# A change to a kernel

A Trainium2 kernel in Tile for eight cores. Each change is traced through the code before it is run; then its result is given, and at the end why.

## The inputs

From the reference program:

~~~python
D_MODEL = 1024
BATCH = 1
SEQ = 1024
DEPTH = 1
DEC_BATCH = 1
DEC_SEQ = 256
PAST_LEN = 128
GLA_HEADS = 4
GLA_DK = 64
GLA_DV = 128
GLA_GATE_RANK = 16
GLA_GATE_NORMALIZER = 16.0
GLA_CHUNK = 64
FNET_GROUPS = 4
FNET_GROUP_DIM = 128
PEER_HEADS = 8
PEER_NKEYS = 128
PEER_EXPERTS = PEER_NKEYS * PEER_NKEYS
PEER_QDIM = 256
PEER_TOPK = 16
PEER_TOKEN_BLOCK = 128
PLE_DIM = 256
LN_EPS = 1e-5
RMS_EPS = 1e-6
DEEPNORM_ALPHA = (2.0 * DEPTH) ** 0.25
DEEPNORM_BETA = (8.0 * DEPTH) ** -0.25
QK_WIDTH = GLA_HEADS * GLA_DK
V_WIDTH = GLA_HEADS * GLA_DV
F_WIDTH = FNET_GROUPS * FNET_GROUP_DIM
OFF_Q = 0
OFF_K = OFF_Q + QK_WIDTH
OFF_V = OFF_K + QK_WIDTH
OFF_R = OFF_V + V_WIDTH
OFF_AF = OFF_R + V_WIDTH
OFF_AB = OFF_AF + GLA_GATE_RANK
OFF_F = OFF_AB + GLA_GATE_RANK
IN_COLS = OFF_F + F_WIDTH
kernel_name = 'hybrid_gla_fnet_peer_encoder'
_drawn_inputs = setup_float32
def setup_float32(seed: int = 0) -> dict:
    key = jax.random.key(0)
    ks = jax.random.split(key, 27)
    f32 = jnp.float32
    nrm = lambda k, shape, scale: jax.random.normal(k, shape, f32) * scale
    d = D_MODEL
    return {
        'x_prompt': nrm(ks[0], (BATCH, SEQ, d), 1.0),
        'x_sample': nrm(ks[1], (DEC_BATCH, DEC_SEQ, d), 1.0),
        'p_prompt': nrm(ks[2], (DEPTH, BATCH, SEQ, PLE_DIM), 1.0),
        'p_sample': nrm(ks[3], (DEPTH, DEC_BATCH, DEC_SEQ, PLE_DIM), 1.0),
        'w_in': nrm(ks[4], (DEPTH, d, IN_COLS), d ** -0.5),
        'w_af2': nrm(ks[5], (DEPTH, GLA_GATE_RANK, QK_WIDTH), GLA_GATE_RANK ** -0.5),
        'b_af': nrm(ks[6], (DEPTH, QK_WIDTH), 0.1),
        'w_ab2': nrm(ks[7], (DEPTH, GLA_GATE_RANK, QK_WIDTH), GLA_GATE_RANK ** -0.5),
        'b_ab': nrm(ks[8], (DEPTH, QK_WIDTH), 0.1),
        'gla_norm_g': 1.0 + nrm(ks[9], (DEPTH, GLA_DV), 0.02),
        'w_ao': nrm(ks[10], (DEPTH, V_WIDTH, d), V_WIDTH ** -0.5),
        'w_fo': nrm(ks[11], (DEPTH, F_WIDTH, d), F_WIDTH ** -0.5),
        'w_mg': nrm(ks[12], (DEPTH, d, 2 * d), d ** -0.5),
        'b_mg': nrm(ks[13], (DEPTH, 2 * d), 0.02),
        'w_o': nrm(ks[14], (DEPTH, d, d), DEEPNORM_BETA * d ** -0.5),
        'ln1_g': 1.0 + nrm(ks[15], (DEPTH, d), 0.02),
        'ln1_b': nrm(ks[16], (DEPTH, d), 0.02),
        'w_pq': nrm(ks[17], (DEPTH, d, PEER_HEADS * PEER_QDIM), d ** -0.5),
        'peer_keys': nrm(ks[18], (DEPTH, PEER_HEADS, 2, PEER_NKEYS, PEER_QDIM // 2), (PEER_QDIM // 2) ** -0.5),
        'peer_u': nrm(ks[19], (DEPTH, PEER_EXPERTS, d), d ** -0.5),
        'peer_v': nrm(ks[20], (DEPTH, PEER_EXPERTS, d), DEEPNORM_BETA),
        'w_pg': nrm(ks[21], (DEPTH, d, d), d ** -0.5),
        'w_pe': nrm(ks[22], (DEPTH, PLE_DIM, d), DEEPNORM_BETA * PLE_DIM ** -0.5),
        'ln2_g': 1.0 + nrm(ks[23], (DEPTH, d), 0.02),
        'ln2_b': nrm(ks[24], (DEPTH, d), 0.02),
    }
def setup_float32(seed=0):
    import zlib
    import numpy as np
    out = dict(_drawn_inputs(seed))
    spreads = {}
    factors = {'b_af': 3.037,
     'b_ab': 3.08,
     'gla_norm_g': 3.555,
     'b_mg': 4.754,
     'ln2_g': 2.903,
     'ln2_b': 2.849}
    for name, (base, spread) in spreads.items():
        noise = np.random.default_rng([zlib.crc32(name.encode()), seed]).standard_normal(out[name].shape)
        drawn = base * np.exp(spread * noise) if base else spread * noise
        out[name] = jnp.asarray(drawn.astype(out[name].dtype))
    for name, factor in factors.items():
        out[name] = (out[name] * factor).astype(out[name].dtype)
    return out
def setup_inputs():
    return {k: jnp.asarray(v).astype(jnp.bfloat16) for k, v in setup_float32(0).items()}
~~~

## The kernel

This version passes the check below.

~~~python
import numpy as np
import ml_dtypes
import concourse.bass as bass
from concourse import mybir
from concourse.kernels.custom_comms.mesh import (
    tile_mesh_allgather_device,
    tile_mesh_alltoall_device,
    tile_mesh_einops_device,
    tile_mesh_reducescatter_device,
)
BF = mybir.dt.bfloat16
F32 = mybir.dt.float32
I32 = mybir.dt.int32
ACT = mybir.ActivationFunctionType
OP = mybir.AluOpType
AX = mybir.AxisListType
ALPHA = 2.0 ** 0.25
GROUPS = [list(range(8))]
OFF_Q, OFF_K, OFF_V, OFF_R, OFF_A, OFF_F = 0, 256, 512, 1024, 1536, 1568
SEGS = [(0, 1, 16, 0), (1, 1, 8, 16), (2, 1, 5, 24), (3, 1, 4, 29), (4, 1, 3, 33), (5, 3, 2, 36), (8, 8, 1, 42)]
NC_ = 50
WARM = 32
def input_shard_spec():
    c = ("core_a", "core_b", "hbm")
    return {"peer_u": (None, c, None), "peer_v": (None, c, None)}
def _consts():
    bf = ml_dtypes.bfloat16
    eye = np.eye(128)
    rev = eye[::-1]
    s = np.arange(128)[:, None]
    t = np.arange(128)[None, :]
    m0 = np.where(t >= s, 0.125, 0.0)
    m1 = np.where(t > s, 0.125, 0.0)
    c2 = np.stack([np.concatenate([eye, m0], 1), np.concatenate([rev, m1], 1)])
    cc = np.arange(128)
    ang = 2 * np.pi * np.outer(cc, cc) / 128
    dd = np.concatenate([np.cos(ang), np.sin(ang)], 1) / np.sqrt(128.0)
    iota = np.broadcast_to(np.arange(128), (128, 128))
    b4 = (np.arange(128)[:, None] // 4 == np.arange(128)[None, :] // 4) * 0.25
    cst = np.concatenate([eye, rev, dd, iota, b4], 1)
    def dft(n, half):
        k = np.arange(n)
        out = []
        for d in range(2):
            tt = np.arange(half) if d == 0 else n - 1 - np.arange(half)
            a = 2 * np.pi * ((np.outer(tt, k)) % n) / n
            if n == 1024:
                m = np.concatenate([np.cos(a[:, 0:512]), -np.sin(a[:, 0:512]), np.cos(a[:, 512:514])], 1) / np.sqrt(n)
            else:
                m = np.concatenate([np.cos(a), -np.sin(a)], 1) / np.sqrt(n)
            out.append(m)
        return np.stack(out)
    return (c2.astype(bf), cst.astype(bf), dft(1024, 512).astype(bf), dft(256, 128).astype(bf))
def kernel(tc, ins, outs):
    nc = tc.nc
    V, S, G, T, SY = nc.vector, nc.scalar, nc.gpsimd, nc.tensor, nc.sync
    mm = nc.tensor.matmul
    c2n, cstn, dpn, dsn = _consts()
    c2_d = nc.inline_tensor(c2n, "k_c2")
    cst_d = nc.inline_tensor(cstn, "k_cst")
    dp_d = nc.inline_tensor(dpn, "k_dp")
    ds_d = nc.inline_tensor(dsn, "k_ds")
    pid = nc.partition_id()
    hd = pid // 2
    dr = pid % 2
    DS = bass.ds
    from contextlib import ExitStack
    es = ExitStack()
    pool = es.enter_context(tc.tile_pool(name="pers", bufs=1))
    arena = es.enter_context(tc.tile_pool(name="arena", bufs=1))
    psp = es.enter_context(tc.psum_pool(name="ps", bufs=8))
    ET = mybir.EngineType
    es.enter_context(tc.manual_schedule(engines={ET.PE, ET.SP, ET.Activation}))
    KB = 1024
    def ps(shape=None, dt=F32):
        return psp.tile(shape or [128, 512], dt, tag="ps", name="ps")
    def sb(p, shape, dt, name):
        return p.tile(shape, dt, name=name, tag=name)
    def nbytes(shape, dt):
        n = 1
        for d_ in shape[1:]:
            n *= d_
        return n * mybir.dt.size(dt)
    def at(off, shape, dt, name, bufs=1):
        return arena.tile(shape, dt, name=name, tag=name, bufs=bufs, offset=int(off * KB))
    class Bump:
        def __init__(self, lo, hi):
            self.cur, self.hi = int(lo * KB), int(hi * KB)
        def __call__(self, shape, dt, name, bufs=1):
            n = (nbytes(shape, dt) + 31) // 32 * 32
            t = arena.tile(shape, dt, name=name, tag=name, bufs=bufs, offset=self.cur)
            self.cur += n * bufs
            assert self.cur <= self.hi, (name, self.cur, self.hi)
            return t
    c2 = sb(pool, [128, 256], BF, "c2")
    cst = sb(pool, [128, 768], BF, "cst")
    dmk = sb(pool, [128, 2], F32, "dmk")
    wrm = sb(pool, [128, 128], BF, "wrm")
    V.memset(wrm[:], 0.0)
    def x_load(b):
        xb = at(58, [128, 1024], BF, "xb", bufs=10)
        if b < 8:
            src = ins["x_prompt"][0, DS(dr * ((7 - 2 * b) * 128) + b * 128, 128), :]
        else:
            src = ins["x_sample"][0, DS(dr * ((1 - 2 * (b - 8)) * 128) + (b - 8) * 128, 128), :]
        SY.dma_start(out=xb[:], in_=src)
        return xb
    xbs = [x_load(0)]
    SY.dma_start(out=c2[:], in_=c2_d[DS(dr, 1), :, :].rearrange("o p f -> (o p) f"))
    dm_n = np.zeros((2, 128, 2), np.float32)
    for d in range(2):
        for q in range(4):
            dm_n[d, 32 * q:32 * q + 16, 0] = 1 - d
            dm_n[d, 32 * q + 16:32 * q + 32, 0] = d
        dm_n[d, :, 1] = d
    dm_d = nc.inline_tensor(dm_n, "k_dm")
    permd, mask = c2[:, 0:128], c2[:, 128:256]
    ident, rev, dftd, iota = cst[:, 0:128], cst[:, 128:256], cst[:, 256:512], cst[:, 512:640]
    b4_sb = cst[:, 640:768]
    identf = sb(pool, [128, 128], F32, "identf")
    iotai = sb(pool, [128, 128], I32, "iotai")
    ones = sb(pool, [128, 1], F32, "ones")
    G.memset(ones[:], 1.0)
    onesb = sb(pool, [128, 128], BF, "onesb")
    G.memset(onesb[:], 1.0)
    onesk = sb(pool, [128, 128], BF, "onesk")
    G.memset(onesk[:], 1.0 / 1024)
    epsr = sb(pool, [128, 1], F32, "epsr")
    G.memset(epsr[:], 1e-6)
    epsl = sb(pool, [128, 1], F32, "epsl")
    G.memset(epsl[:], 1e-5 / (ALPHA * ALPHA))
    esc = sb(pool, [128, 1], F32, "esc")
    G.memset(esc[0:64, :], 1.0 / 16)
    G.memset(esc[64:128, :], -1.0 / 16)
    stg = sb(pool, [21, 128], BF, "stg")
    col = sb(pool, [128, 21], F32, "col")
    hbmg = sb(pool, [128, 2], F32, "hbmg")
    hglag = sb(pool, [128, 1], F32, "hglag")
    nbias = sb(pool, [128, 1], F32, "nbias")
    def column_params():
        stp = ps([128, 64], BF)
        T.transpose(stp[:, 0:21], stg[:, :], ident[0:21, 0:21])
        V.tensor_copy(out=col[:], in_=stp[:, 0:21])
        V.tensor_scalar_mul(hbmg[:], col[:, 0:2], 0.5)
        V.tensor_scalar_mul(hglag[:], col[:, 18:19], 0.5)
        V.tensor_sub(nbias[:], col[:, 19:20], col[:, 20:21])
        V.scalar_tensor_tensor(out=nbias[:], in0=nbias[:], scalar=dmk[:, 1:2], in1=col[:, 19:20], op0=OP.mult, op1=OP.subtract)
    rab = Bump(114, 143)
    xTo = rab([128, 8, 160], BF, "xTo")
    xaP = rab([128, 1024], BF, "xaP")
    xaS = rab([32, 1024], BF, "xaS")
    orP = rab([128, 8, 128], BF, "orP")
    orS = rab([32, 8, 128], BF, "orS")
    fr = rab([128, 8, 160], BF, "fr")
    osP = rab([128, 8, 128], BF, "osP")
    osS = rab([32, 8, 128], BF, "osS")
    fs = rab([128, 8, 160], BF, "fs")
    rab.cur += 4096
    keysT = rab([128, 16, 128], BF, "keysT")
    pT = rab([128, 2, 160], BF, "pT")
    ppP = at(47, [128, 256], BF, "ppP")
    ppS = at(47.5, [32, 256], BF, "ppS")
    cp_rr = [0]
    def evac(out, in_):
        cp_rr[0] ^= 1
        if cp_rr[0]:
            V.tensor_copy(out=out, in_=in_)
        else:
            S.copy(out=out, in_=in_)
    ra = Bump(187, 202)
    xT = at(143, [128, 8, 1280], BF, "xT")
    wr = ins["w_in"][0, :, :].rearrange("(k p) c -> p k c", p=128)
    wqk = ra([128, 8, 128], BF, "wqk")
    wva = ra([128, 8, 160], BF, "wva")
    wf = ra([128, 8, 128], BF, "wf")
    wg2 = ra([128, 128], BF, "wg2")
    dfs = ra([128, 512], BF, "dfs")
    vt = ra([128, 10, 128], BF, "vt")
    ktok = ra([128, 10, 64], BF, "ktok")
    r54 = Bump(74, 88.5)
    fT = r54([128, 640], BF, "fT")
    Y = r54([128, 5, 256], BF, "Y")
    aT = r54([128, 1280], BF, "aT")
    wmgc = r54([128, 8, 256], BF, "wmgc")
    dfp = at(98, [128, 4, 1026], BF, "dfp")
    rs32 = Bump(32, 47)
    sp = rs32([128, 1280], F32, "sp")
    Ef = rs32([128, 1280], F32, "Ef")
    B = rs32([128, 10, 128], F32, "B")
    Bf = B[:].rearrange("p c t -> p (c t)")
    GRP = ((0, 512), (512, 512), (1024, 256))
    G.dma_start(out=wg2[0:16, 0:64], in_=ins["w_af2"][0, :, DS(hd * 64, 64)])
    G.dma_start(out=wg2[16:32, 0:64], in_=ins["w_ab2"][0, :, DS(hd * 64, 64)])
    G.dma_start(out=stg[19:20, 0:64], in_=ins["b_af"][:, DS(hd * 64, 64)])
    G.dma_start(out=stg[20:21, 0:64], in_=ins["b_ab"][:, DS(hd * 64, 64)])
    G.dma_start(out=stg[19:20, 64:128], in_=ins["b_af"][:, DS(hd * 64, 64)])
    G.dma_start(out=stg[20:21, 64:128], in_=ins["b_ab"][:, DS(hd * 64, 64)])
    S.dma_start(out=stg[2:10, :], in_=ins["ln1_g"][0, :].rearrange("(k p) -> k p", p=128))
    S.dma_start(out=stg[10:18, :], in_=ins["ln1_b"][0, :].rearrange("(k p) -> k p", p=128))
    S.dma_start(out=stg[18:19, :], in_=ins["gla_norm_g"][:, :])
    G.dma_start(out=stg[0:2, :], in_=ins["b_mg"][0, DS(pid * 256, 256)].rearrange("(k p) -> k p", p=128))
    def va_block(b):
        p = ps()
        for k in range(8):
            mm(p[:, 0:128], xT[:, k, b * 128:(b + 1) * 128], wva[:, k, 0:128], start=(k == 0), stop=(k == 7))
        S.copy(out=vt[:, b, :], in_=p[:, 0:128])
    def gate_rank(g):
        c0, n = GRP[g]
        p = ps()
        for k in range(8):
            q = k % 4
            mm(p[32 * q:32 * q + 32, 0:n], wva[:, k, 128:160], xT[:, k, c0:c0 + n], start=(k < 4), stop=(k > 3), tile_position=(0, 32 * q))
        V.tensor_scalar_mul(aT[:, c0:c0 + n], p[:, 0:n], dmk[:, 0:1])
    def gate_group(g):
        c0, n = GRP[g]
        p = ps()
        mm(p[:, 0:n], wg2[:], aT[:, c0:c0 + n], start=True, stop=True)
        S.activation(out=sp[:, c0:c0 + n], in_=p[:, 0:n], func=ACT.Softplus, scale=-1.0, bias=nbias[:])
    def gate_scan(g):
        c0, n = GRP[g]
        V.tensor_tensor_scan(out=Bf[:, c0:c0 + n], data0=ones[:].to_broadcast([128, n]), data1=sp[:, c0:c0 + n],
                             initial=(Bf[:, c0 - 1:c0] if g == 1 else 0.0), op0=OP.mult, op1=OP.add)
        b0, nb = c0 // 128, n // 128
        (V if g == 2 else G).tensor_tensor(out=Ef[:, c0:c0 + n].rearrange("p (c t) -> p c t", c=nb), in0=B[:, b0:b0 + nb, 63:64].to_broadcast([128, nb, 128]),
                        in1=B[:, b0:b0 + nb, :], op=OP.subtract)
    qkp = []
    def qk_mm(g):
        c0, n = GRP[g]
        p = ps()
        for k in range(8):
            mm(p[:, 0:n], wqk[:, k, :], xT[:, k, c0:c0 + n], start=(k == 0), stop=(k == 7))
        qkp.append(p)
    xbs.append(x_load(1))
    SY.dma_start(out=wva[:, :, 0:128], in_=wr[:, :, DS(hd * 128 + OFF_V, 128)])
    warm0 = sb(pool, [128, 1], F32, "warm0")
    S.activation(out=warm0[:], in_=wrm[:, 0:1], func=ACT.Softplus)
    pw = ps()
    for _ in range(WARM):
        mm(pw[:, 0:128], wrm[:], wrm[:], start=True, stop=True)
    order_a = ExitStack()
    order_a.enter_context(tc.manual_schedule(engines={ET.DVE}))
    for b in range(10):
        if b > 1:
            xbs.append(x_load(b))
        xb = xbs[b]
        if b == 2:
            SY.dma_start(out=wva[:, :, 128:160], in_=wr[:, :, OFF_A:OFF_A + 32])
            SY.dma_start(out=dmk[:], in_=dm_d[DS(dr, 1), :, :].rearrange("o p f -> (o p) f"))
        if b == 3:
            SY.dma_start(out=cst[:], in_=cst_d[:, :])
        if b == 6:
            SY.dma_start(out=wqk[:, :, 0:64], in_=wr[:, :, DS(hd * 64 + OFF_Q, 64)])
            SY.dma_start(out=wqk[:, :, 64:128], in_=wr[:, :, DS(hd * 64 + OFF_K, 64)])
        pt = ps([128, 8, 128], BF)
        for k in range(8):
            T.transpose(pt[:, k, :], xb[:, k * 128:(k + 1) * 128], permd)
        (S.copy if b in (1, 3, 5, 8) else V.tensor_copy)(out=xT[:, :, b * 128:(b + 1) * 128], in_=pt[:])
        if 0 < b < 4:
            va_block(b - 1)
        elif b > 4:
            va_block(b - 2)
        if b == 4:
            V.tensor_copy(out=identf[:], in_=ident)
            V.tensor_copy(out=iotai[:], in_=iota)
            column_params()
            gate_rank(0)
            V.tensor_copy(out=wg2[0:32, 64:128], in_=wg2[0:32, 0:64])
            for q in range(1, 4):
                V.tensor_copy(out=wg2[32 * q:32 * q + 32, :], in_=wg2[0:32, :])
        if b == 8:
            gate_rank(1)
    gate_rank(2)
    gate_group(0)
    gate_scan(0)
    gate_group(1)
    va_block(8)
    gate_group(2)
    for g in (1, 2):
        gate_scan(g)
    va_block(9)
    for g in range(3):
        qk_mm(g)
    order_a.close()
    SY.dma_start(out=wf[:], in_=wr[:, :, DS(hd * 128 + OFF_F, 128)])
    SY.dma_start(out=dfp[:], in_=dp_d[DS(dr, 1), :, :].rearrange("o (b p) f -> p (o b) f", p=128))
    SY.dma_start(out=dfs[:], in_=ds_d[DS(dr, 1), :, :].rearrange("o p f -> (o p) f"))
    uT = at(0, [128, 8, 2048], BF, "uT")
    for (r0, nr) in ((0, 512), (512, 512), (1024, 384)):
        if r0 == 1024:
            SY.dma_start(out=wmgc[:], in_=ins["w_mg"][0, :, DS(pid * 256, 256)].rearrange("(k p) c -> p k c", p=128))
        SY.dma_start_transpose(out=uT[:, :, r0:r0 + nr], in_=ins["peer_u"][0, r0:r0 + nr, :])
    SY.dma_start_transpose(out=keysT[:].rearrange("c g k -> c (g k)").unsqueeze(1), in_=ins["peer_keys"][0].rearrange("h p k c -> (h p k) c"))
    SY.dma_start(out=xaP[:], in_=ins["x_prompt"][0, DS(pid * 128, 128), :])
    SY.dma_start(out=xaS[:], in_=ins["x_sample"][0, DS(pid * 32, 32), :])
    SY.dma_start(out=ppP[:], in_=ins["p_prompt"][0, 0, DS(pid * 128, 128), :])
    SY.dma_start(out=ppS[:], in_=ins["p_sample"][0, 0, DS(pid * 32, 32), :])
    wrr = at(58, [128, 8, 512], BF, "wrr")
    SY.dma_start(out=wrr[:], in_=ins["w_in"][0, :, OFF_R:OFF_R + 512].rearrange("(k p) c -> p k c", p=128))
    wfo = at(66, [128, 4, 1024], BF, "wfo")
    wao = at(90, [128, 4, 1024], BF, "wao")
    def u_load(b):
        ub = at(163, [128, 1024], BF, "ub11") if b == 11 else at(48, [128, 1024], BF, "ub", bufs=4)
        SY.dma_start(out=ub[:], in_=ins["peer_u"][0, b * 128:(b + 1) * 128, :])
        return ub
    def u_tr(b, ub):
        p = ps([128, 8, 128], BF)
        for k in range(8):
            T.transpose(p[:, k, :], ub[:, k * 128:(k + 1) * 128], ident)
        return p
    def u_evac(b, p, e):
        if e:
            V.tensor_copy(out=uT[:, :, b * 128:(b + 1) * 128], in_=p[:])
        else:
            S.copy(out=uT[:, :, b * 128:(b + 1) * 128], in_=p[:])
    for (c0, n) in GRP:
        S.activation(out=Ef[:, c0:c0 + n], in_=Ef[:, c0:c0 + n], func=ACT.Exp, scale=esc[:])
    gam = sb(pool, [64, 10], F32, "gam")
    V.tensor_sub(gam[:, 0:9], B[0:64, 0:9, 63], B[0:64, 1:10, 63])
    S.activation(out=gam[:, 0:9], in_=gam[:, 0:9], func=ACT.Exp, scale=1.0 / 16)
    rx = Bump(163, 171)
    fp = [ps(), ps()]
    for (c0, n, p) in ((0, 512, fp[0]), (1024, 128, fp[1])):
        for k in range(8):
            mm(p[:, 0:n], wf[:, k, :], xT[:, k, c0:c0 + n], start=(k == 0), stop=(k == 7))
    qk = rx([128, 1280], BF, "qk")
    k0 = rx([64, 1280], BF, "k0")
    for g in range(3):
        c0, n = GRP[g]
        p = qkp[g]
        V.tensor_mul(qk[:, c0:c0 + n], p[:, 0:n], Ef[:, c0:c0 + n])
        S.copy(out=k0[:, c0:c0 + n], in_=qk[64:128, c0:c0 + n])
    rd = Bump(171, 187)
    sc = rd([128, 10, 128], BF, "sc")
    Tb = rd([64, 10, 128], BF, "Tb")
    Vs = rd([64, 10, 128], F32, "Vs")
    for (b0, nb) in ((0, 4), (4, 4), (8, 2)):
        p = ps([128, 4, 64], BF)
        for c in range(nb):
            T.transpose(p[:, c, :], k0[:, (b0 + c) * 128:(b0 + c + 1) * 128], ident[0:64, 0:64])
        S.copy(out=ktok[:, b0:b0 + nb, :], in_=p[:, 0:nb, :])
        p = ps()
        for c in range(nb):
            cc = b0 + c
            mm(p[:, c * 128:(c + 1) * 128], k0[:, cc * 128:(cc + 1) * 128], qk[0:64, cc * 128:(cc + 1) * 128], start=True, stop=True)
        V.scalar_tensor_tensor(out=sc[:, b0:b0 + nb, :], in0=p[:, 0:nb * 128].rearrange("p (c t) -> p c t", c=nb), scalar=3.0e38,
                               in1=mask.unsqueeze(1).to_broadcast([128, nb, 128]), op0=OP.min, op1=OP.mult)
    for (b0, cl) in ((0, range(0, 4)), (4, range(4, 7)), (8, range(8, 9))):
        p = ps()
        for c in cl:
            j = c - b0
            mm(p[0:64, j * 128:(j + 1) * 128], ktok[:, c, :], vt[:, c, :], start=True, stop=True)
        for c in cl:
            j = c - b0
            if c in (0, 8):
                V.tensor_copy(out=Vs[:, c, :], in_=p[0:64, j * 128:(j + 1) * 128])
            else:
                V.scalar_tensor_tensor(out=Vs[:, c, :], in0=Vs[:, c - 1, :], scalar=gam[:, c - 1:c], in1=p[0:64, j * 128:(j + 1) * 128],
                                       op0=OP.mult, op1=OP.add)
            G.tensor_scalar(out=Tb[:, c + 1, :], in0=Vs[:, c, :], scalar1=gam[:, c:c + 1], scalar2=0.125, op0=OP.mult, op1=OP.mult)
    evac(fT[:, 0:512], fp[0][:])
    evac(fT[:, 512:640], fp[1][:, 0:128])
    for b in range(5):
        p = ps()
        mm(p[:, 0:256], fT[:, b * 128:(b + 1) * 128], dftd, start=True, stop=True)
        S.copy(out=Y[:, b, :], in_=p[:, 0:256])
    pc, pn = ps(), ps()
    pn1 = ps([128, 2], F32)
    for b in range(4):
        mm(pc[:], Y[:, b, 0:128], dfp[:, b, 0:512], start=(b == 0), stop=(b == 3))
        mm(pn1[:], Y[:, b, 0:128], dfp[:, b, 1024:1026], start=(b == 0), stop=(b == 3))
    for b in range(4):
        mm(pn[:], Y[:, b, 128:256], dfp[:, b, 512:1024], start=(b == 0), stop=(b == 3))
    dcs = r54([128, 512], F32, "dcs")
    S.copy(out=dcs[:], in_=pc[:])
    dns = r54([128, 512], F32, "dns")
    S.copy(out=dns[:], in_=pn[:])
    V.tensor_add(fs[:, 0:4, 0:128], dcs[:].rearrange("p (s t) -> p s t", s=4), dns[:].rearrange("p (s t) -> p s t", s=4))
    for s_ in range(5, 8):
        hi = 1024 - 128 * s_
        G.tensor_sub(fs[:, s_, 0:128], dcs[:, hi:hi - 128:-1], dns[:, hi:hi - 128:-1])
    G.tensor_sub(fs[:, 4, 1:128], dcs[:, 511:384:-1], dns[:, 511:384:-1])
    V.tensor_copy(out=fs[:, 4, 0:1], in_=pn1[:, 0:1])
    p = ps()
    for cs in range(2):
        mm(p[:, 0:256], Y[:, 4, cs * 128:(cs + 1) * 128], dfs[:, cs * 256:(cs + 1) * 256], start=(cs == 0), stop=(cs == 1))
    evac(fs[:, :, 128:160], p[:, 0:256].rearrange("p (s t) -> p s t", s=8))
    grP = at(42, [128, 8, 2, 128], BF, "grP")
    grS = at(46, [128, 8, 2, 32], BF, "grS")
    flat = lambda t: t[:].rearrange("p r j t -> p r (j t)")
    cx = ExitStack()
    cc = cx.enter_context(tc.collective(replica_groups=GROUPS, shared_outs=[fr[:], orP[:], orS[:], flat(grP), flat(grS)], sems=5))
    def exchange(n, dst, src):
        inc = cc.remote_dma_broadcast_einops(dst, src, remote_sem=cc.sems[n], rearrange="R P S F -> S P R F")
        cc.wait_inc(cc.sems[n], inc, acquire=[dst])
    exchange(0, fr[:], fs[:])
    wo = at(98, [128, 8, 1024], BF, "wo")
    S.dma_start(out=wfo[:], in_=ins["w_fo"][0, :, :].rearrange("(k p) c -> p k c", p=128))
    def p_transpose():
        p = ps([128, 2, 160], BF)
        for k in range(2):
            T.transpose(p[:, k, 0:128], ppP[:, k * 128:(k + 1) * 128], ident)
        for k in range(2):
            T.transpose(p[:, k, 128:160], ppS[:, k * 128:(k + 1) * 128], ident[0:32, 0:32])
        S.copy(out=pT[:], in_=p[:])
    def x_transpose(q):
        p = ps([128, 4, 160], BF)
        for k in range(4):
            kk = 4 * q + k
            T.transpose(p[:, k, 0:128], xaP[:, kk * 128:(kk + 1) * 128], ident)
        for k in range(4):
            kk = 4 * q + k
            T.transpose(p[:, k, 128:160], xaS[:, kk * 128:(kk + 1) * 128], ident[0:32, 0:32])
        S.copy(out=xTo[:, 4 * q:4 * q + 4, :], in_=p[:])
    rg = Bump(163, 173)
    gst = rg([128, 2, 1280], BF, "gst")
    gsP = rg([128, 8, 2, 128], BF, "gsP")
    gsS = rg([128, 8, 2, 32], BF, "gsS")
    def gate_mm(gg, m):
        c0, n = GRP[gg]
        p = ps()
        for k in range(8):
            mm(p[:, 0:n], wmgc[:, k, m * 128:(m + 1) * 128], xT[:, k, c0:c0 + n], start=(k == 0), stop=(k == 7))
        S.activation(out=gst[:, m, c0:c0 + n], in_=p[:, 0:n], func=ACT.Tanh, scale=0.5, bias=hbmg[:, m:m + 1])
        if m and c0 < 1024:
            for b in range(c0 // 128, (c0 + n) // 128):
                V.tensor_copy(out=gsP[:, DS(dr * (7 - 2 * b) + b, 1), :, :], in_=gst[:, :, b * 128:(b + 1) * 128].unsqueeze(1))
        elif m:
            for u in range(8):
                (V if u < 4 else G).tensor_copy(out=gsS[:, DS(dr * (7 - 2 * u) + u, 1), :, :], in_=gst[:, :, 1024 + u * 32:1056 + u * 32].unsqueeze(1))
    ubs = {}
    def late_loads():
        def wo_load(hf, e):
            e.dma_start(out=wo[:, 4 * hf:4 * hf + 4, :], in_=ins["w_o"][0, hf * 512:hf * 512 + 512, :].rearrange("(k p) c -> p k c", p=128))
        S.dma_start(out=wao[:], in_=ins["w_ao"][0, :, :].rearrange("(k p) c -> p k c", p=128))
        wo_load(0, S)
        yield
        yield
        yield
        ubs[11] = u_load(11)
        wo_load(1, SY)
        for b in range(12, 16):
            ubs[b] = u_load(b)
        yield
    late = late_loads()
    gate_mm(0, 0)
    for c0 in (0, 4):
        po = [ps() for _ in range(4)]
        for c in range(c0, c0 + 4):
            mm(po[c - c0][:, 0:128], sc[:, c, :], vt[:, c, :], start=True, stop=(c == 0))
        for c in range(max(c0, 1), c0 + 4):
            mm(po[c - c0][:, 0:128], qk[0:64, c * 128:(c + 1) * 128], Tb[:, c, :], start=False, stop=True)
        for c in range(c0, c0 + 4):
            V.tensor_copy(out=osP[:, DS(dr * (7 - 2 * c) + c, 1), :], in_=po[c - c0][:, 0:128].unsqueeze(1))
        if c0 == 0:
            for q in range(2):
                x_transpose(q)
            p_transpose()
    exchange(1, orP[:], osP[:])
    for c in (8, 9):
        po = [ps() for _ in range(4)]
        for u in range(4):
            mm(po[u][0:32, 0:128], sc[:, c, u * 32:u * 32 + 32], vt[:, c, :], start=True, stop=(c == 8))
        if c == 9:
            for u in range(4):
                mm(po[u][0:32, 0:128], qk[0:64, c * 128 + u * 32:c * 128 + u * 32 + 32], Tb[:, 9, :], start=False, stop=True)
        for u in range(4):
            t = 4 * (c - 8) + u
            V.tensor_copy(out=osS[:, DS(dr * (7 - 2 * t) + t, 1), :], in_=po[u][0:32, 0:128].unsqueeze(1))
    exchange(2, orS[:], osS[:])
    rh = Bump(32, 47)
    hT = rh([128, 8, 160], BF, "hT")
    zT = rh([128, 8, 160], F32, "zT")
    rb = Bump(173, 202)
    M3 = ((0, 3), (3, 3), (6, 2))
    order_b = ExitStack()
    order_b.enter_context(tc.manual_schedule(engines={ET.DVE}))
    frs = rb([128, 4, 160], BF, "frs")
    V.tensor_add(frs[:], fr[:, 0::2, :], fr[:, 1::2, :])
    gate_mm(0, 1)
    next(late)
    aoT = rb([128, 4, 160], BF, "aoT")
    osq, ot, rr = [], [], []
    for q in range(2):
        p = ps([128, 2, 160], F32)
        for j in range(2):
            h = 2 * q + j
            mm(p[:, j, 0:128], orP[:, 2 * h, :], ident, start=True, stop=False)
            mm(p[:, j, 0:128], orP[:, 2 * h + 1, :], rev, start=False, stop=True)
        for j in range(2):
            h = 2 * q + j
            mm(p[:, j, 128:160], orS[:, 2 * h, :], ident[0:32, 0:32], start=True, stop=False)
            mm(p[:, j, 128:160], orS[:, 2 * h + 1, :], rev[0:32, 96:128], start=False, stop=True)
        osq.append(rb([128, 2, 160], BF, f"osq{q}"))
        S.activation(out=osq[q][:], in_=p[:], func=ACT.Square)
        ot.append(rb([128, 2, 160], F32, f"ot{q}"))
        V.tensor_scalar_mul(ot[q][:], p[:], hglag[:])
    gate_mm(1, 0)
    next(late)
    rp = []
    for q2 in range(2):
        p2 = ps([128, 2, 160], F32)
        mm(p2[:], onesb[:], osq[q2][:], start=True, stop=True)
        rp.append(p2)
    warm = sb(pool, [128, 1], F32, "warm")
    S.activation(out=warm[:], in_=ones[:], func=ACT.Ln)
    for q2 in range(2):
        rr.append(rb([128, 2, 160], F32, f"rr{q2}"))
        S.activation(out=rr[q2][:], in_=rp[q2][:], func=ACT.Ln, scale=1.0 / 128, bias=epsr[:])
    gate_mm(1, 1)
    next(late)
    exchange(3, flat(grP), flat(gsP))
    gate_mm(2, 0)
    gate_mm(2, 1)
    exchange(4, flat(grS), flat(gsS))
    cx.close()
    hall = at(143, [128, 8, 8, 160], BF, "hall")
    cc = cx.enter_context(tc.collective(replica_groups=GROUPS, shared_outs=[hall[:]], sems=1))
    rx2 = Bump(165, 171)
    wpq = []
    for q in range(4):
        wpq.append(at(58 + 8 * q, [128, 8, 512], BF, f"wpq{q}"))
    for q in range(2):
        S.activation(out=rr[q][:], in_=rr[q][:], func=ACT.Exp, scale=-0.5)
        V.tensor_mul(ot[q][:], ot[q][:], rr[q][:])
    next(late)
    srT = [rb([128, 2, 160], F32, f"srT{q}") for q in range(2)]
    pr = []
    for q in range(2):
        p = ps([128, 2, 160], F32)
        for h in range(2):
            for k in range(8):
                mm(p[:, h, :], wrr[:, k, (2 * q + h) * 128:(2 * q + h + 1) * 128], xTo[:, k, :], start=(k == 0), stop=(k == 7))
        pr.append(p)
    for q in range(2):
        S.activation(out=srT[q][:], in_=pr[q][:], func=ACT.Tanh, scale=0.5)
        V.scalar_tensor_tensor(out=srT[q][:], in0=srT[q][:], scalar=1.0, in1=pr[q][:], op0=OP.add, op1=OP.mult)
        V.tensor_mul(aoT[:, 2 * q:2 * q + 2, :], ot[q][:], srT[q][:])
    def gated(out, r, p):
        for (gr, t0, n) in ((grP, 0, 128), (grS, 128, 32)):
            V.scalar_tensor_tensor(out=out[:, :, t0:t0 + n], in0=gr[:, r, :, ::-1] if r % 2 else gr[:, r, :, :], scalar=1.0,
                                   in1=p[:, :, t0:t0 + n], op0=OP.add, op1=OP.mult)
    bf2 = rb([128, 8, 160], F32, "bf2")
    for r in range(4):
        p = ps([128, 2, 160], F32)
        for j in range(2):
            m = 2 * r + j
            for k in range(4):
                mm(p[:, j, :], wfo[:, k, m * 128:(m + 1) * 128], frs[:, k, :], start=(k == 0), stop=(k == 3))
        gated(bf2[:, 2 * r:2 * r + 2, :], 4 + r, p)
    for q in (0,):
        SY.dma_start(out=wpq[q][:], in_=ins["w_pq"][0, :, q * 512:(q + 1) * 512].rearrange("(k p) c -> p k c", p=128))
    S.activation(out=warm[:], in_=ones[:], func=ACT.Sqrt)
    mg = rb([128, 8, 160], BF, "mg")
    for r in range(4):
        p = ps([128, 2, 160], F32)
        for j in range(2):
            m = 2 * r + j
            for k in range(4):
                mm(p[:, j, :], wao[:, k, m * 128:(m + 1) * 128], aoT[:, k, :], start=(k == 0), stop=(k == 3))
        t1 = rx2([128, 2, 160], F32, f"t1_{r}")
        gated(t1[:], r, p)
        (V if r > 1 else G).tensor_tensor(out=mg[:, 2 * r:2 * r + 2, :], in0=t1[:], in1=bf2[:, 2 * r:2 * r + 2, :], op=OP.add)
    wpe = at(90, [128, 2, 1024], BF, "wpe")
    SY.dma_start(out=wpe[:], in_=ins["w_pe"][0, :, :].rearrange("(k p) c -> p k c", p=128))
    for q in (1, 2, 3):
        SY.dma_start(out=wpq[q][:], in_=ins["w_pq"][0, :, q * 512:(q + 1) * 512].rearrange("(k p) c -> p k c", p=128))
    zb = rb([128, 8, 160], BF, "zb")
    zq = rb([128, 8, 160], BF, "zq")
    for (m0, nm_) in M3:
        p = ps([128, 3, 160], F32)
        for m in range(m0, m0 + nm_):
            for k in range(8):
                mm(p[:, m - m0, :], wo[:, k, m * 128:(m + 1) * 128], mg[:, k, :], start=(k == 0), stop=(k == 7))
        ms = slice(m0, m0 + nm_)
        V.scalar_tensor_tensor(out=zT[:, ms, :], in0=p[:, 0:nm_, :], scalar=0.5 / ALPHA, in1=xTo[:, ms, :], op0=OP.mult, op1=OP.add)
        S.activation(out=zq[:, ms, :], in_=zT[:, ms, :], func=ACT.Square)
        V.tensor_copy(out=zb[:, ms, :], in_=zT[:, ms, :])
    p1 = ps([128, 160], F32)
    p2 = ps([128, 160], F32)
    for ks in (range(0, 6), range(6, 8)):
        for (p, zz) in ((p1, zb), (p2, zq)):
            for k in ks:
                mm(p[:], onesk[:], zz[:, k, :], start=(k == 0), stop=(k == 7))
    up = [u_tr(b, ubs[b]) for b in range(11, 16)]
    base = {"P": at(130, [128, 1024], F32, "baseP"), "S": at(134, [128, 256], F32, "baseS")}
    pe_ = [ps(), ps(), ps([128, 256], F32)]
    for hf in range(2):
        for k in range(2):
            mm(pe_[hf][:], pT[:, k, 0:128], wpe[:, k, hf * 512:hf * 512 + 512], start=(k == 0), stop=(k == 1))
    for k in range(2):
        for q in range(4):
            mm(pe_[2][32 * q:32 * q + 32, :], pT[:, k, 128:160], wpe[:, k, 256 * q:256 * q + 256], start=(k == 0), stop=(k == 1), tile_position=(0, 32 * q))
    mean = rb([128, 160], F32, "mean")
    S.copy(out=mean[:], in_=p1[:])
    var = rb([128, 160], F32, "var")
    V.tensor_mul(var[:], mean[:], mean[:])
    V.tensor_sub(var[:], p2[:], var[:])
    V.tensor_scalar(out=var[:], in0=var[:], scalar1=0.0, scalar2=1e-5 / (ALPHA * ALPHA), op0=OP.max, op1=OP.add)
    S.activation(out=var[:], in_=var[:], func=ACT.Sqrt)
    def norm(k0_, nk, e, stat, op):
        zs = zT[:, k0_:k0_ + nk, :]
        e.tensor_tensor(out=zs, in0=zs, in1=stat[:].unsqueeze(1).to_broadcast([128, nk, 160]), op=op)
    norm(6, 2, G, mean, OP.subtract)
    norm(3, 3, G, mean, OP.subtract)
    norm(0, 3, V, mean, OP.subtract)
    V.reciprocal(out=var[:], in_=var[:])
    norm(0, 3, V, var, OP.mult)
    norm(3, 3, V, var, OP.mult)
    norm(6, 2, G, var, OP.mult)
    for b in (11, 12):
        u_evac(b, up[b - 11], 0)
    for kk in range(8):
        if kk % 2:
            S.activation(out=hT[:, kk, :], in_=zT[:, kk, :], func=ACT.Identity, scale=col[:, 2 + kk:3 + kk], bias=col[:, 10 + kk:11 + kk])
        else:
            e = G if kk == 6 else V
            e.tensor_scalar(out=hT[:, kk, :], in0=zT[:, kk, :], scalar1=col[:, 2 + kk:3 + kk], scalar2=col[:, 10 + kk:11 + kk], op0=OP.mult, op1=OP.add)
    for b in (13, 14, 15):
        u_evac(b, up[b - 11], 1)
    for hf in range(2):
        S.copy(out=base["P"][:, hf * 512:hf * 512 + 512], in_=pe_[hf][:])
    S.copy(out=base["S"][:], in_=pe_[2][:])
    order_b.close()
    inc = cc.remote_dma_broadcast_einops(hall[:], hT[:], remote_sem=cc.sems[0], repeat="R p k t -> S p R k t")
    cc.wait_inc(cc.sems[0], inc, acquire=[hall[:]])
    cx.close()
    wpg = at(98, [128, 8, 1024], BF, "wpg")
    sk = at(163, [128, 20, 128], I32, "sk")
    rq = Bump(173, 183)
    qhi = rq([128, 16, 160], BF, "qhi")
    qlo = rq([128, 16, 160], BF, "qlo")
    iob = iotai[:].unsqueeze(1).to_broadcast([128, 4, 128])
    def pack(q, p):
        V.scalar_tensor_tensor(out=sk[:, 4 * q:4 * q + 4, :], in0=p[:].bitcast(I32).rearrange("p (u k) -> p u k", u=4), scalar=-128,
                               in1=iob, op0=OP.bitwise_and, op1=OP.bitwise_or)
    def scores(q):
        p = ps()
        for u in range(4):
            m = 4 * q + u
            mm(p[:, u * 128:(u + 1) * 128], qhi[:, m, 0:128], keysT[:, m, :], start=True, stop=False)
            mm(p[:, u * 128:(u + 1) * 128], qlo[:, m, 0:128], keysT[:, m, :], start=False, stop=True)
        pack(q, p)
    for q in range(4):
        for u in range(4):
            m = 4 * q + u
            p = ps()
            for k in range(8):
                mm(p[:, 0:160], wpq[q][:, k, u * 128:(u + 1) * 128], hT[:, k, :], start=(k == 0), stop=(k == 7))
            S.copy(out=qhi[:, m, :], in_=p[:, 0:160])
            if m == 1:
                S.dma_start(out=wpg[:], in_=ins["w_pg"][0, :, :].rearrange("(k p) c -> p k c", p=128))
            V.tensor_sub(qlo[:, m, :], p[:, 0:160], qhi[:, m, :])
            if q and u == 1:
                scores(q - 1)
    ph = ps([128, 8, 128], BF)
    for k in range(8):
        T.transpose(ph[:, k, :], hT[:, k, 0:128], ident)
    scores(3)
    p = ps()
    for qd in range(4):
        for u in range(4):
            m = 4 * qd + u
            o = p[32 * qd:32 * qd + 32, u * 128:(u + 1) * 128]
            mm(o, qhi[:, m, 128:160], keysT[:, m, :], start=True, stop=False, tile_position=(0, 32 * qd))
            mm(o, qlo[:, m, 128:160], keysT[:, m, :], start=False, stop=True, tile_position=(0, 32 * qd))
    pack(4, p)
    ent = at(48, [128, 3, 160], F32, "ent")
    gAs = [at(58, [128, 16, 4, 8, 16], BF, "gA0"), at(74, [128, 16, 4, 8, 16], BF, "gA1"), at(90, [128, 16, 2, 8, 16], BF, "gA2")]
    CK = ((0, 64), (64, 64), (128, 32))
    def u_group(ck, i):
        t0, n = CK[ck]
        p = ps([128, 8, n], F32)
        for k in range(8):
            mm(p[:], uT[:, k, i * 128:(i + 1) * 128], hall[:, :, k, t0:t0 + n], start=(k == 0), stop=(k == 7))
        S.activation(out=gAs[ck][:, i, :, :, :].rearrange("p j r t -> p r j t"),
                     in_=p[:].rearrange("p r (j t) -> p r j t", t=16), func=ACT.Gelu)
    for i in range(4):
        u_group(0, i)
    rl = Bump(122, 130)
    phf = ph[:].rearrange("p k d -> p (k d)")
    for hf in range(2):
        sl = slice(hf * 512, hf * 512 + 512)
        p = ps()
        for k in range(8):
            mm(p[:], hT[:, k, 0:128], wpg[:, k, sl], start=(k == 0), stop=(k == 7))
        tg = rl([128, 512], F32, "tg" + str(hf))
        S.activation(out=tg[:], in_=p[:], func=ACT.Tanh, scale=0.5)
        V.scalar_tensor_tensor(out=tg[:], in0=tg[:], scalar=1.0, in1=base["P"][:, sl], op0=OP.add, op1=OP.mult)
        V.scalar_tensor_tensor(out=base["P"][:, sl], in0=tg[:], scalar=0.5 / ALPHA, in1=phf[:, sl], op0=OP.mult, op1=OP.add)
    p, p3 = ps([128, 256], F32), ps([128, 256], F32)
    for k in range(8):
        for q in range(4):
            mm(p[32 * q:32 * q + 32, :], hT[:, k, 128:160], wpg[:, k, 256 * q:256 * q + 256], start=(k == 0), stop=(k == 7), tile_position=(0, 32 * q))
    for k in range(2):
        for q in range(4):
            mm(p3[32 * q:32 * q + 32, k * 128:(k + 1) * 128], hT[:, 2 * q + k, 128:160], ident, start=True, stop=True, tile_position=(0, 32 * q))
    tg = rl([128, 256], F32, "tgS")
    S.activation(out=tg[:], in_=p[:], func=ACT.Tanh, scale=0.5)
    V.scalar_tensor_tensor(out=tg[:], in0=tg[:], scalar=1.0, in1=base["S"][:], op0=OP.add, op1=OP.mult)
    V.scalar_tensor_tensor(out=base["S"][:], in0=tg[:], scalar=0.5 / ALPHA, in1=p3[:], op0=OP.mult, op1=OP.add)
    rs_ = Bump(183, 202)
    skf = sk[:].bitcast(F32)
    vt_ = rs_([128, 20, 16], F32, "vt_")
    tmps = [rs_([128, 128], F32, "tmpa"), rs_([128, 128], F32, "tmpb")]
    def top16(dst, src, tmp, fill=-3.0e38):
        V.max(out=dst[:, 0:8], in_=src)
        V.match_replace(out=tmp, in_to_replace=dst[:, 0:8], in_values=src, imm_value=fill)
        V.max(out=dst[:, 8:16], in_=tmp)
    for u in range(20):
        top16(vt_[:, u, :], skf[:, u, :], tmps[u % 2][:])
    ixi = rs_([128, 20, 16], I32, "ixi")
    V.tensor_scalar(out=ixi[:], in0=vt_[:].bitcast(I32), scalar1=127, scalar2=None, op0=OP.bitwise_and)
    ixf = rs_([128, 20, 16], F32, "ixf")
    V.tensor_copy(out=ixf[:], in_=ixi[:])
    G.tensor_scalar_mul(ixf[:, 0::2, :], ixf[:, 0::2, :], 128.0)
    cand = rs_([128, 10, NC_], F32, "cand")
    code = rs_([128, 10, NC_], F32, "code")
    for (dst, srct, e) in ((cand, vt_, V), (code, ixf, G)):
        s1, s2 = srct[:, 0::2, :], srct[:, 1::2, :]
        for (a0, na, nb, off) in SEGS:
            o = dst[:, :, off:off + na * nb]
            if nb == 1:
                i0, i1 = s1[:, :, a0:a0 + na], s2[:, :, 0:1].to_broadcast([128, 10, na])
            elif na == 1:
                i0, i1 = s1[:, :, a0:a0 + 1].to_broadcast([128, 10, nb]), s2[:, :, 0:nb]
            else:
                o = o.rearrange("p h (a b) -> p h a b", a=na)
                i0 = s1[:, :, a0:a0 + na].unsqueeze(3).to_broadcast([128, 10, na, nb])
                i1 = s2[:, :, 0:nb].unsqueeze(2).to_broadcast([128, 10, na, nb])
            e.tensor_tensor(out=o, in0=i0, in1=i1, op=OP.add)
    tv = rs_([128, 10, 16], F32, "tv")
    for h in range(10):
        top16(tv[:, h, :], cand[:, h, :], tmps[h % 2][:, 0:NC_])
    msk = rs_([128, 10, NC_], F32, "msk")
    V.tensor_tensor(out=msk[:], in0=cand[:], in1=tv[:, :, 15:16].to_broadcast([128, 10, NC_]), op=OP.is_ge)
    ex = rs_([128, 10, NC_], F32, "ex")
    V.tensor_tensor(out=ex[:], in0=cand[:], in1=tv[:, :, 0:1].to_broadcast([128, 10, NC_]), op=OP.subtract)
    S.activation(out=ex[:], in_=ex[:], func=ACT.Exp)
    for i in range(4, 8):
        u_group(0, i)
    V.tensor_mul(ex[:], ex[:], msk[:])
    Z = sb(pool, [128, 10], F32, "Z")
    V.tensor_reduce(out=Z[:], in_=ex[:], axis=AX.X, op=OP.add)
    rz = sb(pool, [128, 10], F32, "rz")
    V.reciprocal(out=rz[:], in_=Z[:])
    exi = rs_([128, 10, NC_], I32, "exi")
    V.tensor_scalar(out=exi[:], in0=ex[:], scalar1=1023.0, scalar2=None, op0=OP.mult)
    key = rs_([128, 10, NC_], F32, "key")
    V.scalar_tensor_tensor(out=key[:], in0=code[:], scalar=1024.0, in1=exi[:], op0=OP.mult, op1=OP.add)
    V.tensor_mul(key[:], key[:], msk[:])
    kv = rs_([128, 10, 16], F32, "kv")
    for h in range(10):
        top16(kv[:, h, :], key[:, h, :], tmps[h % 2][:, 0:NC_], fill=-1.0)
    rk2 = Bump(163, 173)
    ki = rk2([128, 10, 16], I32, "ki")
    V.tensor_copy(out=ki[:], in_=kv[:])
    iwj = rk2([128, 3, 10, 16], F32, "iwj")
    kt = rk2([128, 3, 10, 16], I32, "kt")
    V.tensor_scalar(out=kt[:, 0], in0=ki[:], scalar1=17, scalar2=None, op0=OP.logical_shift_right)
    V.tensor_scalar(out=kt[:, 1], in0=ki[:], scalar1=10, scalar2=127, op0=OP.logical_shift_right, op1=OP.bitwise_and)
    V.tensor_scalar(out=kt[:, 2], in0=ki[:], scalar1=1023, scalar2=None, op0=OP.bitwise_and)
    V.tensor_copy(out=iwj[:, 0:2], in_=kt[:, 0:2])
    V.scalar_tensor_tensor(out=iwj[:, 2], in0=kt[:, 2], scalar=1.0 / 1023.0, in1=rz[:].unsqueeze(2).to_broadcast([128, 10, 16]),
                           op0=OP.mult, op1=OP.mult)
    for i in range(8, 12):
        u_group(0, i)
    p = ps([128, 3, 128], F32)
    for q in range(3):
        T.transpose(p[:, q, :], iwj[:, q, 0:8, :].rearrange("p h k -> p (h k)"), identf[:])
    V.tensor_copy(out=ent[:, :, 0:128], in_=p[:])
    p = ps([32, 3, 128], F32)
    for q in range(3):
        T.transpose(p[:, q, :], iwj[:, q, 8:10, :].rearrange("p h k -> p (h k)"), identf[:])
    for qd in range(4):
        V.tensor_copy(out=ent[32 * qd:32 * qd + 32, :, 128:160], in_=p[:, :, 32 * qd:32 * qd + 32])
    ohp = Bump(195, 202)
    oib = [ohp([128, 128], BF, f"oi{i}") for i in range(12)]
    owb = [ohp([128, 128], BF, f"ow{i}") for i in range(12)]
    gss, grs = [], []
    def g_quad(c, q):
        if q == 0:
            gss.append(at(98, [128, 8, 16, 32], BF, "gs", bufs=2))
            grs.append(at(114, [128, 8, 16, 32], BF, "gr", bufs=2))
        gs = gss[c]
        p = ps([128, 4, 128], F32)
        for tt in range(4):
            t = c * 32 + q * 4 + tt
            oi, ow = oib[t % 12], owb[t % 12]
            e = G if tt % 2 else V
            e.tensor_scalar(out=oi[:], in0=iota, scalar1=ent[:, 0, t:t + 1], scalar2=None, op0=OP.is_equal)
            V.tensor_scalar(out=ow[:], in0=iota, scalar1=ent[:, 1, t:t + 1], scalar2=ent[:, 2, t:t + 1], op0=OP.is_equal, op1=OP.mult)
            mm(p[:, tt, :], ow[:], oi[:], start=True, stop=True)
        S.copy(out=gs[:, :, :, q * 4:q * 4 + 4].rearrange("p s i t -> p t (s i)"), in_=p[:])
    def g_send(c):
        tile_mesh_alltoall_device(tc, grs[c][:].rearrange("p r i t -> p r (i t)"), gss[c][:].rearrange("p s i t -> p s (i t)"), replica_groups=GROUPS)
    def g_mul(c):
        for jj in range(2):
            ga = gAs[c // 2][:, :, 2 * (c % 2) + jj, :, :]
            V.tensor_mul(ga, ga, grs[c][:, :, :, jj * 16:jj * 16 + 16].rearrange("p r i t -> p i r t"))
    units = [(0, i, 2) for i in range(12, 16)] + [(1, i, 2) for i in range(16)] + [(2, i, 1) for i in range(16)]
    done = 0
    total = sum(w for _, _, w in units)
    acc = 0
    for (ck, i, w) in units:
        u_group(ck, i)
        acc += w
        while done < 40 and done * total < acc * 40:
            c, q = done // 8, done % 8
            g_quad(c, q)
            if q == 7:
                g_send(c)
            if q == 5 and c > 0:
                g_mul(c - 1)
            done += 1
    g_mul(4)
    vv = at(163, [128, 16, 1024], BF, "vv")
    for q in range(4):
        SY.dma_start(out=vv[:, 4 * q:4 * q + 4, :], in_=ins["peer_v"][0, q * 512:(q + 1) * 512, :].rearrange("(i p) d -> p i d", p=128))
    rf = Bump(0, 32)
    baseq = rf([128, 5, 256], F32, "baseq")
    bc2 = rf([128, 2, 256], BF, "bc2")
    for q in range(4):
        for s_ in range(5):
            bsrc = base["P"][32 * s_:32 * s_ + 32, q * 256:(q + 1) * 256] if s_ < 4 else base["S"][32 * q:32 * q + 32, :]
            SY.dma_start(out=baseq[q::4, s_, :], in_=bsrc)
        SY.dma_start(out=bc2[q::4, 0, :], in_=ins["ln2_g"][0:1, q * 256:(q + 1) * 256].to_broadcast([32, 256]))
        SY.dma_start(out=bc2[q::4, 1, :], in_=ins["ln2_b"][0:1, q * 256:(q + 1) * 256].to_broadcast([32, 256]))
    yq = rf([128, 5, 256], BF, "yq")
    ones4 = sb(pool, [128, 128], F32, "ones4")
    V.tensor_copy(out=ones4[:], in_=b4_sb)
    zsq = rf([128, 256], BF, "zsq")
    fin = {}
    H_ALL = slice(0, 128)
    def finish_stats(s_, y, ph=H_ALL):
        z = rf([128, 256], F32, f"z2_{s_}")
        mv = sb(pool, [128, 2], F32, f"mv2_{s_}")
        V.scalar_tensor_tensor(out=z[ph, :], in0=y, scalar=1.0 / ALPHA, in1=baseq[ph, min(s_, 4), :], op0=OP.mult, op1=OP.add, accum_out=mv[ph, 0:1])
        S.activation(out=zsq[ph, :], in_=z[ph, :], func=ACT.Square, accum_out=mv[ph, 1:2])
        fin[s_] = (z, mv)
    def finish_mean(s_, ph=H_ALL):
        z, mv = fin[s_]
        pm = ps([128, 2], F32)
        mm(pm[ph, :], ones4[ph, ph], mv[ph, :], start=True, stop=True)
        fin[s_] = (z, pm)
    def finish_out(s_, ph=H_ALL):
        z, pm = fin[s_]
        np_ = ph.stop - ph.start
        mq = sb(pool, [128, 4], F32, f"mq_{s_}")
        V.tensor_scalar_mul(mq[ph, 0:2], pm[ph, :], 1.0 / 256)
        V.scalar_tensor_tensor(out=mq[ph, 2:3], in0=mq[ph, 0:1], scalar=mq[ph, 0:1], in1=mq[ph, 1:2], op0=OP.mult, op1=OP.subtract)
        V.tensor_scalar(out=mq[ph, 2:3], in0=mq[ph, 2:3], scalar1=0.0, scalar2=-1.0, op0=OP.min, op1=OP.mult)
        S.activation(out=mq[ph, 3:4], in_=mq[ph, 2:3], func=ACT.Sqrt, bias=epsl[ph, :])
        V.scalar_tensor_tensor(out=z[ph, :], in0=z[ph, :], scalar=mq[ph, 0:1], in1=bc2[ph, 0, :], op0=OP.subtract, op1=OP.mult)
        V.reciprocal(out=mq[ph, 3:4], in_=mq[ph, 3:4])
        ob = rf([128, 256], BF, f"ob{s_}")
        V.scalar_tensor_tensor(out=ob[ph, :], in0=z[ph, :], scalar=mq[ph, 3:4], in1=bc2[ph, 1, :], op0=OP.mult, op1=OP.add)
        def send():
            oa = oas[s_ % 3]
            tile_mesh_einops_device(tc, oa[ph, :, :], ob[ph, :], repeat="R p f -> S p R f", replica_groups=GROUPS, stream="out")
            if s_ < 4:
                ov = outs[0][0, :, :].rearrange("(r p) f -> r p f", p=128)[:, 32 * s_:32 * s_ + 32, :]
            else:
                ov = outs[1][0, :, :].rearrange("(r p) f -> r p f", p=32)[:, ph.start // 4:ph.stop // 4, :]
            SY.dma_start(out=ov.rearrange("r t (q f) -> (t q) r f", q=4), in_=oa[ph, :, :])
        return send
    oas = [rf([128, 8, 256], BF, f"oa{i}") for i in range(3)]
    warm2 = sb(pool, [128, 1], F32, "warm2")
    S.activation(out=warm2[:], in_=ones[:], func=ACT.Sqrt)
    order_f = ExitStack()
    order_f.enter_context(tc.manual_schedule(engines={ET.DVE}))
    def values(j, i, c0, n, p):
        mm(p[:, 0:n], gAs[j // 4][:, i, j % 4, :, :].rearrange("p r t -> p (r t)"), vv[:, i, c0:c0 + n],
           start=(i == 0), stop=(i == 15))
    for j in range(9):
        pp = [ps(), ps()]
        for i in range(16):
            for hf in range(2):
                values(j, i, hf * 512, 512, pp[hf])
            if j % 2 == 0 and j:
                s_ = j // 2 - 1
                if i == 9:
                    finish_stats(s_, yq[:, s_, :])
                elif i == 11:
                    finish_mean(s_)
                    finish_out(s_)()
        ys = at(195, [128, 1024], BF, "ys", bufs=2)
        V.tensor_copy(out=ys[:, 0:512], in_=pp[0][:])
        S.copy(out=ys[:, 512:1024], in_=pp[1][:])
        dst = yq[64 * (j % 2):64 * (j % 2) + 64, j // 2, :]
        tile_mesh_reducescatter_device(tc, dst, ys[:], "R (S p) (q f) -> S (p q) f", replica_groups=GROUPS, op=OP.add, sizes={"q": 4})
    y9 = at(58, [128, 8, 256], BF, "y9")
    lo, hi = slice(0, 64), slice(64, 128)
    with tc.collective(replica_groups=GROUPS, shared_outs=[y9[hi, :, :]], sems=1) as cc:
        ys = at(195, [128, 1024], BF, "ys", bufs=2)
        for (c0, n) in ((0, 512), (512, 256), (768, 256)):
            p = ps()
            for i in range(16):
                values(9, i, c0, n, p)
                if c0 == 512 and i == 11:
                    finish_mean(4, lo)
            if c0 == 768:
                V.tensor_copy(out=ys[:, c0:c0 + n], in_=p[:, 0:n])
            else:
                S.copy(out=ys[:, c0:c0 + n], in_=p[:, 0:n])
            if c0 == 0:
                finish_stats(4, yq[lo, 4, :], lo)
            elif c0 == 512:
                send8 = finish_out(4, lo)
        inc = cc.remote_dma_broadcast_einops(y9[hi, :, :], ys[:], remote_sem=cc.sems[0],
                                             rearrange="R (S p) (q f) -> S (p q) R f", sizes={"q": 4})
        cc.wait_inc(cc.sems[0], inc, acquire=[y9[hi, :, :]])
    send8()
    py = ps([128, 256], F32)
    for r in range(8):
        mm(py[hi, :], ident[hi, hi], y9[hi, r, :], start=(r == 0), stop=(r == 7))
    finish_stats(5, py[hi, :], hi)
    finish_mean(5, hi)
    finish_out(5, hi)()
    order_f.close()
    es.close()
~~~

## The check

Each version is built for the chip and then run in the instruction-level simulator with its race detector on. The run must end, and the outputs must be finite and agree with the reference within bounds. A version can fail by a data race, a semaphore race, a deadlock, NaN or inf, wrong values, a read of memory that it has not written, or a refusal by the build. The simulator fills memory that was never written with NaN and refuses most reads of bytes that still belong to an earlier tile. Tile gives a tile its slot at its first write; tiles of one tag take their slots in the order in which the code first writes them, while other ready work may be reordered; a deadlock over slots is found when the kernel is built. The race detector takes semaphore waits and drains, with what follows from them, as order. Queue order serves between TensorE's matmuls and transposes, except in the row-tile case below; on another engine it does not order a compute instruction's write after an earlier compute instruction's read, whatever the distance. It also counts as data races, when nothing orders them, two engines on one PSUM bank and 32-partition quadrant, reads included; two matmuls from different row tiles of one tiling mode into one bank and quadrant; and two Pool instructions in which different Q7 cores both read or both write the same 16 partitions, the cores being counted from each operand's start partition. A wait on an engine's compute instruction covers its earlier compute instructions. Most reads of SBUF or PSUM bytes last written under another tensor's name are refused, padding included.

## Change 1, to the kernel above

~~~diff
--- before.py
+++ after.py
@@ -317,6 +317,8 @@
     gam = sb(pool, [64, 10], F32, "gam")
     V.tensor_sub(gam[:, 0:9], B[0:64, 0:9, 63], B[0:64, 1:10, 63])
     S.activation(out=gam[:, 0:9], in_=gam[:, 0:9], func=ACT.Exp, scale=1.0 / 16)
+    gam8 = sb(pool, [64, 10], F32, "gam8")
+    S.mul(gam8[:, 0:9], gam[:, 0:9], 0.125)
     rx = Bump(163, 171)
     fp = [ps(), ps()]
     for (c0, n, p) in ((0, 512, fp[0]), (1024, 128, fp[1])):
@@ -356,7 +358,8 @@
             else:
                 V.scalar_tensor_tensor(out=Vs[:, c, :], in0=Vs[:, c - 1, :], scalar=gam[:, c - 1:c], in1=p[0:64, j * 128:(j + 1) * 128],
                                        op0=OP.mult, op1=OP.add)
-            G.tensor_scalar(out=Tb[:, c + 1, :], in0=Vs[:, c, :], scalar1=gam[:, c:c + 1], scalar2=0.125, op0=OP.mult, op1=OP.mult)
+            if c in (0, 8):
+                G.tensor_scalar(out=Tb[:, c + 1, :], in0=Vs[:, c, :], scalar1=gam[:, c:c + 1], scalar2=0.125, op0=OP.mult, op1=OP.mult)
     evac(fT[:, 0:512], fp[0][:])
     evac(fT[:, 512:640], fp[1][:, 0:128])
     for b in range(5):
@@ -374,6 +377,8 @@
     S.copy(out=dcs[:], in_=pc[:])
     dns = r54([128, 512], F32, "dns")
     S.copy(out=dns[:], in_=pn[:])
+    for c in range(1, 7):
+        S.activation(out=Tb[:, c + 1, :], in_=Vs[:, c, :], func=ACT.Copy, scale=gam8[:, c:c + 1])
     V.tensor_add(fs[:, 0:4, 0:128], dcs[:].rearrange("p (s t) -> p s t", s=4), dns[:].rearrange("p (s t) -> p s t", s=4))
     for s_ in range(5, 8):
         hi = 1024 - 128 * s_
~~~

### Trace

1. The diff, hunk by hunk.
   - Hunk 1 adds the tile `gam8` ([64, 10] F32, pool `pers`, own tag) and `S.mul(gam8[:, 0:9], gam[:, 0:9], 0.125)` on ScalarE, after the Exp on `gam`.
   - Hunk 2 keeps the GpSimd write of `Tb[:, c + 1, :]` only for `c` in (0, 8).
   - Hunk 3 adds six ScalarE activations after the copy into `dns`: for `c` = 1..6, `Tb[:, c + 1, :]` from `Vs[:, c, :]`, Copy, with scale `gam8[:, c:c + 1]`.

2. Which `Tb` slots are written? The chunk loop runs `c` over 0..3, 4..6 and 8. GpSimd writes slots 1 (`c` = 0) and 9 (`c` = 8). The new loop `range(1, 7)` writes slots 2 to 7. Readers use `Tb[:, c, :]` for `c` = 1..7 in the prompt loops and `Tb[:, 9, :]` for the sample. The set 1..7 and 9 is complete; slots 0 and 8 stay unwritten and unread, as `c` = 8 stops at `stop=(c == 8)`.

3. Are the values equal? Before: Vs·gam·0.125. After: Vs·(gam·0.125), and 0.125 is a power of two, so scaling is exact apart from underflow. If `gam` is very small, the scaled value is negligible as well. The index `gam[:, c:c+1]` becomes `gam8[:, c:c+1]`, the same column; columns 1..6 lie inside the written 0:9. Column 9 of neither is read.

4. Could `gam` hold inf? `gam` is exp((B_c − B_{c+1})/16), with `B` a running sum of softplus, so the exponent is not positive within the prompt. Column 7 spans block 7 to block 8, where the scan restarts at `g` = 2, and `B` falls by a large amount; exp can be large there, possibly inf. `gam8[:, 7]` then carries it, but the new loop stops at 6. Does computing it trip the check? `gam` column 7 already holds the same value in the passing version, and multiplying by 0.125 makes no new NaN or inf. Column 8 compares blocks 8 and 9, in one scan. No new exposure.

5. Is `Copy` with a tensor scale legal? The Trainium skill's page on ScalarE states that ACTIVATE computes func(scale * in + bias) with scale as an immediate or a per-partition pointer. The scale is [64,1] F32 in SBUF, on the same 64 partitions from 0 as input and output. No bias is passed; the default is an immediate zero or a constant, and the printed code does not show it. Copy's operand handling in the back end is named for id 128 only, with no restriction stated. `func=ACT.Copy` does not appear elsewhere, though `S.mul` and `S.copy` are similar forms. Output bf16 in SBUF, input F32 in SBUF: legal.

6. Order between engines. `Vs` is written by VectorE and read by ScalarE; `Tb` is written by ScalarE and read by TensorE. Tile tracks these dependences from the accesses. Same-engine read after write, `gam` to `gam8` and `gam8` to scale, is also traced by Tile.

7. Can a cycle arise under `manual_schedule` of PE, SP and Activation? In ScalarE order, the new activations follow the `dns` copy, which awaits `pn`, whose matmuls need `Y`, hence `fT`, hence `fp`. None needs `Tb`. `Vs` chunks need `p` from PE matmuls issued before the `Y` matmuls, and `gam`, which precedes. TensorE's `Tb` reads come after `gate_mm(0, 0)` and the first `po` matmuls, all later than the new activations. ScalarE work preceding them awaits nothing on those reads. PSUM: the `Vs` banks release after VectorE reads, unaffected by `Tb`.

8. Do addresses still hold? `Tb` sits in `rd`, 171 to 187 KiB: sc 2560, Tb 2560, Vs 5120 bytes, total 10240. `Vs` now lives until the new reads. Overwriting tiles are `rg` at 163–173 (`gst` 5120, gsP 4096, gsS 1024, ends at 173 KiB) and `rb` from 173.

9. `sc` covers 171–173.5 KiB, and `gsP`/`gsS` overlap it; `frs` at 173 overlaps the tail of `sc` and `Tb`. Those overlaps predate the change, and `gsS` and `rb` writes come after the `po` matmuls or wait on release. `Vs` covers 176–181 KiB, overlapped by `rb` tiles such as `osq` and `ot`, first written well after the new reads in ScalarE order. Does a release wait of `Vs` on ScalarE close a loop? The new reads precede every such writer in program order, so no.

10. Space: `gam8` adds 40 bytes, padded to the tile grain, in `pers`. A row of 10 F32 is 40 bytes, 64 after padding to 32. The pers tiles in bytes: c2 512, cst 1536, dmk 32, wrm 256, identf 512, iotai 512, ones 32, onesb and onesk 512, three constants 96, stg 256, col 96, hbmg to nbias 96, three warm tiles 96, gam 64, Z and rz 128, ones4 512, mv2 192, mq 192. They sum to 5632, and 5696 with `gam8`. The arena ends by 202 KiB, 206848 bytes, giving 212544. The Trainium skill's SBUF page gives about 208 KiB usable, 212992 bytes. The remaining margin is at least a few hundred bytes, so it fits on that figure.

11. Weighing. No fault was found. The riskiest new access is the ScalarE read of `Vs[:, c, :]`, kept later than before while `rb` tiles reuse its bytes; it closes because each reusing tile is first written after that read in the code and Tile waits on release. Residual doubts are the narrow space margin and the unprinted bias default of Copy. The forecast is a pass.

Verdict before the run: it passes the check (chance of passing: 85 in 100).

### Result

The version passed the check.

## Why change 1 passed

A near version read memory that it had not written, or went out of bounds:

~~~text
concourse.bass_interp.WorkerFailure: Worker process crashed during simulation: 1 (exit code 1), 2 (exit code 1), 3 (exit code 1), 4 (exit code 1), 5 (exit code 1), 6 (exit code 1), 7 (exit code 1), 8 (exit code 1)
Worker 1 raised RuntimeError: Attempt to read data for sbuf tensor Vs_579 (id: 73) accessed memory that's uninitialized
(The other workers' errors are in this exception's `raised`, and on stderr.)
~~~

From that version to this one:

~~~diff
--- before.py
+++ after.py
@@ -378,5 +378,5 @@
     dns = r54([128, 512], F32, "dns")
     S.copy(out=dns[:], in_=pn[:])
-    for c in range(1, 8):
+    for c in range(1, 7):
         S.activation(out=Tb[:, c + 1, :], in_=Vs[:, c, :], func=ACT.Copy, scale=gam8[:, c:c + 1])
     V.tensor_add(fs[:, 0:4, 0:128], dcs[:].rearrange("p (s t) -> p s t", s=4), dns[:].rearrange("p (s t) -> p s t", s=4))
~~~

The rule comes from the check and the message: most reads of bytes that nothing wrote are refused, the near version's among them. The new loop reads `Vs[:, c, :]`, so its range must stay inside the slots that the chunk loop writes.

That loop runs over `range(0, 4)`, `range(4, 7)` and `range(8, 9)`. `Vs` therefore gets slots 0 to 6 and 8; slots 7 and 9 are never written. `for c in range(1, 7)` reads slots 1 to 6, all written, and fills `Tb` slots 2 to 7. The kept GpSimd write under `if c in (0, 8)` fills slots 1 and 9. The output matmuls read `Tb` slots 1 to 7 and 9, so every slot read has one writer.

The near version had `range(1, 8)`. Its last trip, `c` = 7, reads `Vs[:, 7, :]`, which fits the message that `Vs_579` "accessed memory that's uninitialized". The message names the tensor but not the slot; slot 7 is the only unwritten one in that range. Its result would have gone to `Tb` slot 8, which no matmul reads.

The factors also agree: `gam8` is `gam` times 0.125, and its columns 1 to 6 are written by `S.mul(gam8[:, 0:9], gam[:, 0:9], 0.125)`. The activations stand in the code before the writers that later reuse the bytes of `Vs`, on ScalarE (`osq`, `rr`) and on VectorE (`ot`); Tile makes those wait for the reads.

On a chip. No chip run of this version is shown, and a pass in the simulator leaves that open.

The trace in hindsight. Step 2 decided it, by setting the chunk loop's values 0..3, 4..6 and 8 beside `range(1, 7)`. It applied them to `Tb` only: the written slots of `Vs`, 0 to 6 and 8, were never listed, and step 6 took the writer of `Vs` for granted. Step 4 looked at column 7 of `gam`, not at slot 7 of `Vs`.

One detail of step 9 is false: it places `ot` in ScalarE order, but `V.tensor_scalar_mul(ot[q][:], p[:], hglag[:])` writes it on VectorE. Its conclusion stands, since that write also comes after the new reads in the code and Tile orders it after them. Recounted: `Vs` lies at 176 to 181 KiB; the `pers` sum is 5696 bytes, the total at most 212544, the margin at least a few hundred bytes.

Step 5 left open the unprinted bias default of Copy, and step 10 the narrow space; the pass settles both for the build and the simulator.

To carry over. When a computation is moved out of a loop with gaps in its index into a new loop, list the slots of each source tile that the old loop writes and compare them with the new range, for the input as well as the output.
